# Two-layer hybrid-attention transformer with dense and routed expert feed-forward

A Trainium2 kernel in raw Bass, and a series of changes to it. Each change is traced through the code, then its result is given.

Each of two layers runs `mixer`, which combines softmax attention, retention and attention over a memory; a dense feed-forward follows the first layer and eight routed experts follow the second. Weights arrive in nine raw slots, ACT and DVE split each load into a high and a low part in one of three split slots, and PE multiplies with both parts. `landed`, `hi_ready`, `lo_ready` and `weights_used` carry a load from its arrival to its release. PE transposes activations into PSUM, DVE scales them, and ACT and DVE split them through `turned`, `turn_scaled`, `turn_hi` and `turn_lo`. The eight PSUM banks are shared by PE, ACT and DVE, and counted semaphores keep the engines apart on each bank.

## The inputs

The reference program's inputs, by name, type and shape:

~~~text
x: float32 [1, 256, 1024]
mem: float32 [1, 256, 1024]
attn_norm_g: float32 [2, 1024]
w_in: float32 [2, 1024, 2564]
forget_bias: float32 [2, 4]
fox_q_norm_g: float32 [2, 64]
fox_k_norm_g: float32 [2, 64]
mem_q_norm_g: float32 [2, 64]
mem_k_norm_g: float32 [2, 64]
mem_norm_g: float32 [2, 1024]
w_mem_kv: float32 [2, 1024, 512]
out_norm_g: float32 [2, 1024]
w_out: float32 [2, 1024, 1024]
ffn_norm_g: float32 [2, 1024]
dense_w_gate: float32 [1, 1024, 2752]
dense_w_up: float32 [1, 1024, 2752]
dense_w_down: float32 [1, 2752, 1024]
router_w: float32 [1, 1024, 8]
expert_w_gate: float32 [1, 8, 1024, 2752]
expert_w_up: float32 [1, 8, 1024, 2752]
expert_w_down: float32 [1, 8, 2752, 1024]
~~~

## The kernel

This version passes the check below. Parts that the changes do not touch are left out, as marked.

~~~python
from contextlib import ExitStack
import numpy as np
import concourse.bass as bass
from concourse import mybir
F32 = mybir.dt.float32
F32R = mybir.dt.float32r
BF16 = mybir.dt.bfloat16
I32 = mybir.dt.int32
U32 = mybir.dt.uint32
ACT = mybir.ActivationFunctionType
ALU = mybir.AluOpType
AX = mybir.AxisListType
P = 128
SEQ, D = 256, 1024
NB = SEQ // P
KT = D // P
DEPTH = 2
RH, RDV = 4, 128
DH = 64
H = 4
QK = H * DH
EPS = 1e-6
SCALE = DH ** -0.5
D_FF = 2752
E_ = 8
W = 512
LAST = D_FF - (D_FF // W - 1) * W
CH = [W] * (D_FF // W - 1) + [-(-LAST // 256) * 128, LAST - -(-LAST // 256) * 128]
C0 = [sum(CH[:c]) for c in range(len(CH))]
assert all(256 < n <= W for n in CH)
NCH = len(CH)
RAW, SPLIT = 9, 3
SLOT = 2080
LPC = 6
assert (LPC * NCH) % RAW == 0 and RAW % SPLIT == 0
NEG = -1e30
RQ, RV, RG, FQ, FV, FF, MQ = 0, 512, 1024, 1536, 2048, 2304, 2308
G_ATT, G_FFN, G_OUT, G_MEM = 0, 16, 32, 48
G_FQ, G_FK, G_MQ, G_MK = 64, 66, 68, 70
BIAS, ROUT = 72, 80
NPAR = ROUT + KT * E_
T_ID = 0
T_DEC = T_ID + P
T_COS = T_DEC + 4 * SEQ
T_SIN = T_COS + NB * 32
T_TRI = T_SIN + NB * 32
T_ONE = T_TRI + P
T_MASK = T_ONE + P
T_IOTA = T_MASK + P
NTAB = T_IOTA + P
AR_AUG, AR_FV, AR_RQK, AR_RV = 0, 1056, 1568, 2592
AR_FT, AR_MQT, AR_PF, AR_PT = 3616, 5664, 6176, 8224
NAR = AR_PT + 1536
HEAD_AT = [0, 2, 1, 3]
def loads_of_trunk():
    out = [("kv", l, h) for l in range(DEPTH) for h in range(2)]
    for l in range(DEPTH):
        out += [("in", l, FQ, W, h) for h in range(2)]
        out += [("in", l, FV, QK + H, None), ("in", l, MQ, QK, None)]
        out += [("in", l, c, W, h) for c in (RQ, RV, RG) for h in range(2)]
        out += [("out", l, h) for h in range(4)]
        if l == 0:
            for c in range(NCH):
                out += [("gate", c, h) for h in range(2)]
                down = [("down", c - 1, h) for h in range(2) if c]
                up = [("up", c, h) for h in range(2)]
                out += up + down if c == NCH - 1 else down + up
            out += [("down", NCH - 1, h) for h in range(2)]
    return out
LOADS = loads_of_trunk()
MOE0 = len(LOADS)
MOE_LOADS = E_ * NCH * LPC
LAYER_LOADS = 14
KV0, IN0 = 0, 4
DENSE0 = IN0 + LAYER_LOADS
IN1 = DENSE0 + NCH * LPC
def build(nc, x, mem, w_in, w_mem_kv, w_out, dwg, dwu, dwd, ewg, ewu, ewd, par, tab, out):
    with ExitStack() as ctx:
        def sb(name, shape, dt=F32):
            return ctx.enter_context(nc.sbuf_tensor(name, shape, dt))
        sems = {}
        def sem(name):
            if name not in sems:
                sems[name] = ctx.enter_context(nc.semaphore("s_" + name))
            return sems[name]
# ... lines 86 to 117 left out
        ps = ctx.enter_context(nc.psum_tensor("ps", [P, 8, W], F32))
        with nc.sbuf_tensor("arena", [P, NAR], F32) as arena:
# ... lines 120 to 180 left out
        def source_of(n):
# ... lines 182 to 190 left out
            return ffn_source(dwg[0], dwu[0], dwd[0], *kind)
        def moe_order(first):
            return [("gate", 0), ("gate", 1), ("up", 0), ("up", 1)] + ([] if first else [("down", 0), ("down", 1)])
        PAIR = 2 * NCH * LPC
        def first_of(it, par, c):
            return isinstance(it, int) and par == 0 and c == 0
        def moe_number(rnd, it, par, c, j):
# ... lines 198 to 201 left out
        def landed(eng, n, it=0):
            eng.wait_ge(sem(f"landed{n % RAW}"), counted(16 * (n // RAW + 1), it, PAIR // RAW * 16))
        def used(eng, n, it=0):
            eng.wait_ge(sem("weights_used"), counted(n + 1, it))
        def split_hi(eng, n, shape, it=0):
# ... lines 207 to 210 left out
            eng.activation(whi[0:rows, n % SPLIT, 0:k * cols], raw[0:rows, n % RAW, 0:k * cols],
                           ACT.Copy).then_inc(sem("hi_ready"), 1)
        def split_lo(eng, n, shape, it=0):
            eng.wait_ge(sem("hi_ready"), counted(n + 1, it))
# ... lines 215 to 226 left out
        def moe_stages(rnd, it):
            out = []
            for par in range(2):
                for c in range(NCH):
                    for j, (kind, h) in enumerate(moe_order(first_of(it, par, c))):
                        out.append((par, c, j, moe_number(rnd, it, par, c, j),
                                    ffn_shape(kind, (c - 1) % NCH if kind == "down" else c, h)))
            return out
        def split_pair(split, eng, rnd, it, after):
            loads = moe_stages(rnd, it)
            if not (isinstance(it, int) and rnd == 0):
                for _, _, _, n, shape in loads[:SPLIT]:
                    split(eng, n, shape, it)
            for i, (par, c, j, n, _) in enumerate(loads):
                after(par, c, moe_order(first_of(it, par, c))[j], n)
                if i + SPLIT < len(loads):
                    split(eng, loads[i + SPLIT][3], loads[i + SPLIT][4], it)
        FLUSH = [ffn_shape("down", NCH - 1, h) for h in range(2)]
        TURNS = {"mem0": 0, "mem1": 1, "att0": 2, "out0": 3, "ffn0": 4, "att1": 5, "out1": 6, "ffn1": 7}
        TURNED = {name: i for i, name in enumerate(n for n in TURNS if n != "mem1")}
        X_ADDED = {"ffn0": 0, "att1": NB, "ffn1": 2 * NB}
        SCALED = {"att0": 0, "ffn0": 1, "att1": 2, "ffn1": 3}
        UNITS = [(u % NB, u // NB) for u in range(2 * NB)]
        def turn_bank(name, u):
            return (0 if name == "att1" else 4) + u
        def stationary(name):
            if name != "mem1":
                return sthi, stlo
            return (t[:, :, :].rearrange("p b (k t) -> p b k t", k=KT) for t in (tokhi, toklo))
        GAIN = {"mem0": G_MEM, "mem1": G_MEM + KT, "att0": G_ATT, "att1": G_ATT + KT, "out0": G_OUT,
                "out1": G_OUT + KT, "ffn0": G_FFN, "ffn1": G_FFN + KT}
        SQ = {name: i for i, name in enumerate(
            ("fqk0", "mq0", "mk", "fo0", "ro0", "mo0", "fqk1", "mq1", "fo1", "ro1", "mo1"))}
        DENSE_UNITS = NB * NCH
# ... lines 261 to 304 left out
        def _(pe):
# ... lines 306 to 312 left out
            def stat(b, k):
                return sthi[:, b, k, :], stlo[:, b, k, :]
            def turn(name, units=range(4)):
                for u in units:
                    b, half = UNITS[u]
                    src = xres if name in X_ADDED or name == "att0" else tok
                    if name == "mem0":
                        pe.wait_ge(sem(f"mem_in{b}"), 16)
                    elif name == "att0":
                        pe.wait_ge(sem("x_in"), 16)
                        pe.wait_ge(sem("turn_scaled"), 4 * TURNS["mem1"] + u + 1)
                    elif name in X_ADDED:
                        pe.wait_ge(sem("x_added"), X_ADDED[name] + b + 1)
                    elif half == 0:
                        pe.wait_ge(sem("ret_rows"), NB * int(name[-1]) + b + 1)
                    else:
                        pe.wait_ge(sem("mem_rows"), NB * int(name[-1]) + b + 1)
                    for k in range(4):
                        d0 = (half * 4 + k) * P
                        last = pe.transpose(ps[:, turn_bank(name, u), k * P:(k + 1) * P], src[:, b, d0:d0 + P], ident)
                    last.then_inc(sem("turned"), 1)
            def turned_in(name, u):
                pe.wait_ge(sem("turn_lo"), 4 * TURNS[name] + u + 1)
# ... lines 336 to 357 left out
            def mixer(l, n):
# ... lines 359 to 372 left out
                pe.matmul(sum1, tri, logf[:, 1], start=True, stop=False)
                pe.matmul(sum1, ones, logf[:, 0], start=False, stop=True).then_inc(sem("logf_summed"), 1)
                pe.wait_ge(sem("fqk_rows"), v)
                project(n + 6, 0, W, 2)
# ... lines 377 to 455 left out
                for b in range(NB):
                    pe.wait_ge(sem("m_exp"), NB * l + b + 1)
                    transposes(lambda i: ps[:, 2 + 2 * b + i // 4, (i % 4) * P:(i % 4 + 1) * P],
                               [pm[b][:, HEAD_AT[h], j * P:(j + 1) * P] for h in range(H) for j in range(NB)])\
                        .then_inc(sem("m_pturned"), 1)
                pe.wait_ge(sem("m_pT"), NB * v)
                for b in range(NB):
                    for h in range(H):
                        dst = ps[:, 6, b * QK + h * DH:b * QK + (h + 1) * DH]
                        for j in range(NB):
                            last = pe.matmul(dst, mpT[b][:, 2 * h + j, :], mval[:, l, j, h * DH:(h + 1) * DH],
                                             start=(j == 0), stop=(j == NB - 1))
                last.then_inc(sem("m_valued"), 1)
                for q in range(4):
                    m = n + 10 + q
                    if q < 2:
                        turn(f"out{l}", (2 * q, 2 * q + 1))
                    pe.wait_ge(sem("lo_ready"), m + 1)
                    for b in range(NB):
                        turned_in(f"out{l}", NB * (q // 2) + b)
                        for k in range(2):
                            for half in range(2):
                                last = product(ps[:, 2 * b + half, :], P, stat(b, 2 * q + k), m, k, 2, D,
                                               half * W, (half + 1) * W, start=(q == 0 and k == 0), stop=(q == 3 and k == 1))
                        if q == 3 and b == 0:
                            last.then_inc(sem("block_summed"), 1)
                    last.then_inc(sem("weights_used"), 1)
            def widths(kind, n, it, c, h, nb, par, bank, unit, fresh=None):
                pe.wait_ge(sem("lo_ready"), counted(n + 1, it))
                for b in range(nb):
                    if fresh:
                        turned_in(fresh, NB * h + b)
                    if h == 0 and unit + b >= nb:
                        pe.wait_ge(sem("silu_done" if kind == "gate" else "hidden_ready"),
                                   counted(unit + b - nb + 1, it, 2 * NCH))
                    for k in range(4):
                        last = product(ps[:, bank + b, 0:CH[c]], P, stat(b if nb > 1 else par, 4 * h + k), n, k, 4,
                                       CH[c], 0, CH[c], start=(h == 0 and k == 0), stop=(h == 1 and k == 3))
                last.then_inc(sem("weights_used"), 1)
            def turn_hidden(it, c, nb, bank, unit):
                for b in range(nb):
                    pe.wait_ge(sem("hidden_ready"), counted(unit + b + 1, it, 2 * NCH))
                    if unit + b >= nb:
                        pe.wait_ge(sem("hid_lo"), counted(unit + b - nb + 1, it, 2 * NCH))
                    for k in range(-(-CH[c] // P)):
                        f = min(P, CH[c] - k * P)
                        last = pe.transpose(ps[0:f, bank + b, k * P:(k + 1) * P], hid[:, b, k * P:k * P + f], ident)
                    last.then_inc(sem("hid_turned"), 1)
            def down(n, it, c, h, nb, unit, start, stop):
                pe.wait_ge(sem("lo_ready"), counted(n + 1, it))
                rows, nk, _ = ffn_shape("down", c, h)
                for b in range(nb):
                    if h == 0:
                        pe.wait_ge(sem("hid_lo"), counted(unit + b + 1, it, 2 * NCH))
                    for k in range(nk):
                        kk = 2 * h + k
                        for half in range(2):
                            last = product(ps[:, 4 + 2 * b + half, :], rows,
                                           (hidhi[0:rows, b, kk, :], hidlo[0:rows, b, kk, :]), n, k, nk, D,
                                           half * W, (half + 1) * W, start=(start and h == 0 and k == 0),
                                           stop=(stop and h == 1 and k == nk - 1))
                    if stop and h == 1 and b < nb - 1:
                        last.then_inc(sem("block_summed"), 1)
                last.then_inc(sem("weights_used"), 1)
            mixer(0, IN0)
            turn("ffn0")
            n = DENSE0
            for c in range(NCH):
                fresh = "ffn0" if c == 0 else None
                widths("gate", n, 0, c, 0, NB, 0, 0, NB * c, fresh)
                if c:
                    turn_hidden(0, c - 1, NB, 2, NB * (c - 1))
                widths("gate", n + 1, 0, c, 1, NB, 0, 0, NB * c, fresh)
                n += 2
                if 0 < c < NCH - 1:
                    for h in range(2):
                        down(n + h, 0, c - 1, h, NB, NB * (c - 1), c == 1, False)
                    n += 2
                if c == NCH - 1:
                    pe.wait_ge(sem("hid_lo"), NB * c)
                for h in range(2):
                    widths("up", n + h, 0, c, h, NB, 0, 2, NB * c)
                n += 2
            down(n, 0, NCH - 2, 0, NB, NB * (NCH - 2), False, False)
            turn_hidden(0, NCH - 1, NB, 2, NB * (NCH - 1))
            down(n + 1, 0, NCH - 2, 1, NB, NB * (NCH - 2), False, False)
            n += 2
            for h in range(2):
                down(n + h, 0, NCH - 1, h, NB, NB * (NCH - 1), False, True)
            turn("att1")
            mixer(1, IN1)
            turn("ffn1")
            pe.wait_ge(sem("router_lo"), 1)
            for k in range(KT):
                if k % (KT // 2) == 0:
                    for b in range(NB):
# ... lines 552 to 566 left out
            pe.matmul(total, ones, sel[:, 0], start=True, stop=False)
            pe.matmul(total, ones, sel[:, 1], start=False, stop=True).then_inc(sem("ranked"), 1)
            def turn_onehot(k, it):
                pe.wait_ge(sem("onehot_ready"), counted(k + 1, it, 2))
                if k:
# ... lines 572 to 584 left out
            def gather(k, it, half):
# ... lines 586 to 589 left out
                transposes(lambda t: ps[:, 3, t * P:(t + 1) * P],
                           [tok[:, 0, (4 * half + t) * P:(4 * half + t + 1) * P] for t in range(4)])\
                    .then_inc(sem("gathered"), 1)
            def scatter(k, it, par, b):
                pe.wait_ge(sem("out_copied"), counted(k + 1, it, 2))
                if 2 * k + b:
# ... lines 596 to 601 left out
            def expert_pair(rnd, it):
                for par in range(2):
                    k = rnd * E_ + par
                    before = not (isinstance(it, int) and par == 0)
                    for c in range(NCH):
                        u = DENSE_UNITS + k * NCH + c
                        def at(j):
                            return moe_number(rnd, it, par, c, j)
                        if c == 0:
                            pe.wait_ge(sem("gathered_lo"), counted(2 * k + 2, it, 4))
                        for h in range(2):
                            widths("gate", at(h), it, c, h, 1, par, 0, u)
                        if c or before:
                            turn_hidden(it, (c - 1) % NCH, 1, 1, u - 1)
                        if c == 2:
                            if before:
                                scatter(k - 1, it, 1 - par, 1)
                            turn_onehot(k + 1, it)
                        for h in range(2):
                            widths("up", at(2 + h), it, c, h, 1, par, 2, u)
                        if c == 1 and before:
                            scatter(k - 1, it, 1 - par, 0)
                        if c in (2, 3):
                            collect(k + 1, it, c - 2)
                        if c == 4:
                            gather(k + 1, it, 0)
                        if c == 1 and (k or not isinstance(it, int)):
                            pe.wait_ge(sem("out_copied"), counted(k, it, 2))
                        if c or before:
                            for h in range(2):
                                down(at(4 + h), it, (c - 1) % NCH, h, 1, u - 1, c == 1, c == 0)
                        if c == 4:
                            gather(k + 1, it, 1)
# ... lines 635 to 657 left out
        def _(act):
            own = [0]
            def then(ins):
                own[0] += 1
                ins.then_inc(sem("act_step"), 1)
                act.wait_ge(sem("act_step"), own[0])
            def step(n):
                ahead(split_hi, act, n)
            def turn(name, units=range(4)):
                hi, _ = stationary(name)
                for u in units:
                    b, half = UNITS[u]
                    act.wait_ge(sem("turn_scaled"), 4 * TURNS[name] + u + 1)
                    act.activation(hi[:, b, 4 * half:4 * half + 4, :].rearrange("p k t -> p (k t)"), scaled[:, u % 2, :],
                                   ACT.Copy).then_inc(sem("turn_hi"), 1)
            def by_row(dst, src, func, scales):
                for b in range(NB):
                    last = act.activation(dst[:, b], src[:, b], func, scale=scales[:, b:b + 1])
                return last
            def squares(name, dst, src, scales=None):
                if SQ[name]:
                    act.wait_ge(sem("sq_summed"), SQ[name])
                if scales is None:
                    act.activation(dst, src, ACT.Square).then_inc(sem("sq_done"), 1)
                else:
                    by_row(dst, src, ACT.Square, scales).then_inc(sem("sq_done"), 1)
            def memory_values(l):
                act.wait_ge(sem("mem_scale"), 1)
                used(act, KV0 + 2 * l + 1)
                by_row(mem_rows[l], ps[:, 2 * l:2 * l + 2, 0:QK], ACT.Copy, mem_scale)
                by_row(mval[:, l, :, :], ps[:, 2 * l:2 * l + 2, QK:2 * QK], ACT.Copy, mem_scale).then_inc(sem("kv_copied"), 1)
            def memory_squares():
                act.wait_ge(sem("kv_copied"), DEPTH)
# ... lines 691 to 707 left out
            def mixer(l, n):
                v = l + 1
                step(n)
                step(n + 1)
                act.wait_ge(sem("row_scale"), SCALED[f"att{l}"] + 1)
                squares(f"fqk{l}", sq_early[:, :, :], ps[:, 0:2, :], row_scale)
                step(n + 2)
                act.wait_ge(sem("z_ready"), v)
                then(act.activation(st[:, 88:96], st[:, 80:88], ACT.Exp, scale=-1.0))
                act.activation(st[:, 96:104], st[:, 88:96], ACT.Ln, bias=1.0).then_inc(sem("ln_done"), 1)
                step(n + 3)
                squares(f"mq{l}", sq_early[:, :, 0:QK], ps[:, 6:8, 0:QK], row_scale)
                if l == 0:
                    memory_squares()
                step(n + 4)
                step(n + 5)
                step(n + 6)
                act.wait_ge(sem("f_turned"), v)
                act.activation(fT[0:66, H:2 * H, :].rearrange("p h t -> p (h t)"),
                               ps[0:66, 6:8, :].rearrange("p c t -> p (c t)"), ACT.Copy,
                               scale=prm[0:66, G_FK + l:G_FK + l + 1]).then_inc(sem("f_T"), 1)
                act.wait_ge(sem("r_turned"), v)
                act.activation(rT.rearrange("p c t -> p (c t)"), ps[:, 2:4, :].rearrange("p c t -> p (c t)"), ACT.Copy)\
                    .then_inc(sem("r_T"), 1)
                by_row(rval[:, :, :], ps[:, 0:2, :], ACT.Copy, row_scale).then_inc(sem("rv_copied"), 1)
                def exps(b, src, dst, at, maxed, done):
                    act.wait_ge(sem(maxed), NB * l + b + 1)
                    for a in range(H):
                        c = at + b * H + a
                        last = act.activation(dst[:, a, :], src(a), ACT.Exp, bias=st[:, c:c + 1],
                                              accum_out=st[:, c + 8:c + 9])
                    last.then_inc(sem(done), 1)
                exps(0, lambda a: ps[:, 4, a * P:(a + 1) * P], pf0, 32, "f_max", "f_exp")
                exps(1, lambda a: ps[:, 5 + a // 2, (a % 2) * SEQ:(a % 2 + 1) * SEQ], pf1, 32, "f_max", "f_exp")
                step(n + 7)
                step(n + 8)
                used(act, n + 9)
                by_row(yret, ps[:, 0:2, :], ACT.Silu, row_scale).then_inc(sem("gate_silu"), 1)
                act.wait_ge(sem("f_pturned"), NB * l + 1)
                act.activation(fpT0.rearrange("p h t -> p (h t)"), ps[:, 4, :], ACT.Copy).then_inc(sem("f_pT"), 1)
                exps(0, lambda a: ps[:, 2 + a // 2, (a % 2) * SEQ:(a % 2 + 1) * SEQ], pm[0], 48, "m_max", "m_exp")
                step(n + 9)
                act.wait_ge(sem("f_out"), v)
                squares(f"fo{l}", scaled[:, :, 0:QK], yfox)
                exps(1, lambda a: ps[:, 4 + a // 2, (a % 2) * SEQ:(a % 2 + 1) * SEQ], pm[1], 48, "m_max", "m_exp")
                act.wait_ge(sem("r_valued"), v)
                squares(f"ro{l}", scaled[:, :, :], ps[:, 0:2, :])
                for b in range(NB):
                    act.wait_ge(sem("m_pturned"), NB * l + b + 1)
                    act.activation(mpT[b].rearrange("p h t -> p (h t)"),
                                   ps[:, 2 + 2 * b:4 + 2 * b, :].rearrange("p c t -> p (c t)"), ACT.Copy)\
                        .then_inc(sem("m_pT"), 1)
                turn(f"out{l}", (0, 1))
                act.wait_ge(sem("m_out"), v)
                squares(f"mo{l}", scaled[:, :, 0:QK], ymem)
                turn(f"out{l}", (2, 3))
                for q in range(3):
                    step(n + 10 + q)
                next_turn(f"ffn{l}", n + 13)
            def next_turn(name, n):
                used(act, n)
                turn(name)
                for b in range(NB):
                    last = act.activation(tok[:, b, :], xres[:, b, :], ACT.Square, accum_out=sum_sq[:, b:b + 1])
                last.then_inc(sem("x_squared"), 1)
                step(n)
            def silus(it, c, nb, bank, unit):
                for b in range(nb):
                    if unit + b >= nb:
                        act.wait_ge(sem("hidden_ready"), counted(unit + b - nb + 1, it, 2 * NCH))
                    scale = row_scale[:, b:b + 1] if nb > 1 else 1.0
                    act.activation(sil[:, b, 0:CH[c]], ps[:, bank + b, 0:CH[c]], ACT.Silu, scale=scale)\
                        .then_inc(sem("silu_done"), 1)
            def hidden_hi(it, c, nb, bank, unit):
                for b in range(nb):
                    act.wait_ge(sem("hid_turned"), counted(unit + b + 1, it, 2 * NCH))
                    full, rest = CH[c] // P, CH[c] % P
                    last = act.activation(hidhi[:, b, 0:full, :].rearrange("p k t -> p (k t)"), ps[:, bank + b, 0:full * P],
                                          ACT.Copy)
                    if rest:
                        last = act.activation(hidhi[0:rest, b, full, :], ps[0:rest, bank + b, full * P:(full + 1) * P], ACT.Copy)
                    last.then_inc(sem("hid_hi"), 1)
            mixer(0, IN0)
            n = DENSE0
            act.wait_ge(sem("row_scale"), SCALED["ffn0"] + 1)
            for c in range(NCH):
                step(n)
                if c:
                    hidden_hi(0, c - 1, NB, 2, NB * (c - 1))
                used(act, n + 1)
                silus(0, c, NB, 0, NB * c)
                step(n + 1)
                for i in range(4 if 0 < c < NCH - 1 else 2):
                    step(n + 2 + i)
                n += LPC if 0 < c < NCH - 1 else 4
            step(n)
            used(act, n + 1)
            hidden_hi(0, NCH - 1, NB, 2, NB * (NCH - 1))
            step(n + 1)
            n += 2
            step(n)
            next_turn("att1", n + 1)
            mixer(1, IN1)
            act.wait_ge(sem("logits_summed"), 1)
            act.activation(hid[0:E_, 0, 0:SEQ], ps[0:E_, 0, 0:SEQ], ACT.Copy).then_inc(sem("logits_copied"), 1)
            act.wait_ge(sem("row_scale"), SCALED["ffn1"] + 1)
            by_row(tokhi[:, :, :], xres[:, :, :], ACT.Copy, row_scale).then_inc(sem("rows_hi"), 1)
            act.wait_ge(sem("top_two"), 1)
            act.activation(st[:, 108:110], st[:, 106:108], ACT.Exp).then_inc(sem("gate_exp"), 1)
# ... lines 817 to 820 left out
            def rows_copy(k, it, half):
                act.wait_ge(sem("collected"), counted(2 * k + half + 1, it, 4))
                if half == 0 and (k or not isinstance(it, int)):
                    act.wait_ge(sem("gathered"), counted(2 * k, it, 4))
                act.activation(tok[:, 0, half * W:(half + 1) * W], ps[:, 3, :], ACT.Copy).then_inc(sem("rows_copied"), 1)
            def gathered_hi(k, it, par, half):
                act.wait_ge(sem("gathered_scaled"), counted(2 * k + half + 1, it, 4))
                act.activation(sthi[:, par, 4 * half:4 * half + 4, :].rearrange("p k t -> p (k t)"), scaled[:, half, :],
                               ACT.Copy).then_inc(sem("gathered_hi"), 1)
            def out_copy(k, it):
                if k or not isinstance(it, int):
                    act.wait_ge(sem("scattered"), counted(2 * k, it, 4))
                act.activation(outhi[:, :], ps[:, 4:6, :].rearrange("p c n -> p (c n)"), ACT.Copy).then_inc(sem("out_hi"), 1)
            def expert_pair(rnd, it):
                def after(par, c, what, n):
                    k = rnd * E_ + par
                    u = DENSE_UNITS + k * NCH + c
                    before = not (isinstance(it, int) and par == 0)
                    if what in (("gate", 1), ("down", 1)) and (what[0] == "gate" or c == 0):
                        used(act, n, it)
                    if what == ("gate", 1):
                        silus(it, c, 1, 0, u)
                        if c or before:
                            hidden_hi(it, (c - 1) % NCH, 1, 1, u - 1)
                    if c == 2 and what == ("up", 0):
                        onehot_out(k + 1, it, 1 - par)
                    if what == ("down", 1) and c in (2, 3):
                        rows_copy(k + 1, it, c - 2)
                    if (c, what) in ((4, ("down", 1)), (5, ("up", 0))):
                        gathered_hi(k + 1, it, 1 - par, c - 4)
                    if what == ("down", 1) and c == 0:
                        out_copy(k - 1, it)
                split_pair(split_hi, act, rnd, it, after)
            def expert_round(rnd):
                expert_pair(rnd, 0)
# ... lines 856 to 875 left out
        def _(dve):
            own = [0]
            def then(ins):
                own[0] += 1
                ins.then_inc(sem("dve_step"), 1)
                dve.wait_ge(sem("dve_step"), own[0])
            def step(n):
                ahead(split_lo, dve, n)
            def flat(t):
                return t.rearrange("p k t -> p (k t)")
            def scale_unit(src, gain, half, dst, done):
                g = prm[:, gain + 4 * half:gain + 4 * half + 4].unsqueeze(2).to_broadcast([P, 4, P])
                dve.tensor_tensor(dst.rearrange("p (k t) -> p k t", k=4), src.rearrange("p (k t) -> p k t", k=4),
                                  g, ALU.mult).then_inc(sem(done), 1)
            def turn(name, units=range(4)):
                _, to = stationary(name)
                hi, _ = stationary(name)
                def lo(u):
                    b, half = UNITS[u]
                    dve.wait_ge(sem("turn_hi"), 4 * TURNS[name] + u + 1)
                    dve.tensor_tensor(flat(to[:, b, 4 * half:4 * half + 4, :]), scaled[:, u % 2, :],
                                      flat(hi[:, b, 4 * half:4 * half + 4, :]).bitcast(F32), ALU.subtract)\
                        .then_inc(sem("turn_lo"), 1)
                for u in units:
                    g = 4 * TURNS[name] + u
                    dve.wait_ge(sem("turned"), 4 * TURNED.get(name, 0) + u + 1)
                    if g >= 2:
                        dve.wait_ge(sem("turn_lo"), g - 1)
                    scale_unit(ps[:, turn_bank(name, u), :], GAIN[name], UNITS[u][1], scaled[:, u % 2, :], "turn_scaled")
                    if u > units[0]:
                        lo(u - 1)
                lo(units[-1])
            def inverse_rms(n, width, y, x=None):
# ... lines 909 to 919 left out
                return last
            def row_scales(src, dst, done, count, after):
                dve.wait_ge(sem("turn_lo"), 4 * (TURNS[after] + 1))
                for b in range(NB):
                    then(dve.tensor_tensor_reduce(out=scaled[:, :, :].rearrange("p a n -> p (a n)"), in0=src[:, b, :],
# ... lines 925 to 932 left out
            def head_scales(name, sq, width, hh, rows=None):
                dve.wait_ge(sem("sq_done"), SQ[name] + 1)
                dve.tensor_reduce(st[:, 0:NB * hh].rearrange("p (b h) -> p b h", b=NB),
                                  sq.rearrange("p b (h d) -> p b h d", d=width), AX.X, ALU.add)\
                    .then_inc(sem("sq_summed"), 1)
                dve.wait_ge(sem("sq_summed"), SQ[name] + 1)
                then(inverse_rms(NB * hh, width, st[:, 16:16 + NB * hh]))
                r = st[:, 16:16 + NB * hh].rearrange("p (b h) -> p b h", b=NB)
                if rows is not None:
                    then(dve.tensor_tensor(r, r, rows[:, :].unsqueeze(2).to_broadcast([P, NB, hh]), ALU.mult))
                return r
            def by_head(dst, src, scales, width):
                hh = scales.shape[2]
                return dve.tensor_tensor(dst if len(dst.shape) == 4 else dst.rearrange("p b (h d) -> p b h d", d=width),
                                         src.rearrange("p b (h d) -> p b h d", d=width),
                                         scales.unsqueeze(3).to_broadcast([P, NB, hh, width]), ALU.mult)
            def memory_keys():
# ... lines 950 to 955 left out
                for l in range(DEPTH):
                    r = st[:, 16 + 8 * l:24 + 8 * l].rearrange("p (b h) -> p b h", b=NB)
                    last = by_head(mem_rows[l], mem_rows[l], r, DH)
                last.then_inc(sem("mk_normed"), 1)
            def memory_turned():
                dve.wait_ge(sem("mk_turned"), 1)
                for l in range(DEPTH):
                    last = dve.tensor_scalar(flat(mkT[:, l, :, :]), ps[:, 2 + l, :], prm[:, G_MK + l:G_MK + l + 1], None,
                                             ALU.mult)
                last.then_inc(sem("mk_T"), 1)
            def next_turn(name, n, banks, late=None):
                count = (n == DENSE0 - 1, n == IN1 - 1, n == MOE0 - 1).index(True)
                for b in range(NB):
                    if b:
                        used(dve, n)
                    else:
                        dve.wait_ge(sem("block_summed"), count + 1)
                    at = banks + 2 * b
                    dve.tensor_tensor(xres[:, b, :], xres[:, b, :], flat(ps[:, at:at + 2, :]), ALU.add)\
                        .then_inc(sem("x_added"), 1)
                turn(name)
                if late is not None:
                    step(late)
                dve.wait_ge(sem("x_squared"), count + 1)
                inverse_rms(NB, D, row_scale[:, :], sum_sq[:, :]).then_inc(sem("row_scale"), 1)
                dve.wait_ge(sem("row_scale"), SCALED[name] + 1)
                if n < MOE0 - 1:
                    step(n)
            dve.wait_ge(sem("params"), 16)
            turn("mem0")
            split_lo(dve, 0, shape_of(0))
            split_lo(dve, 1, shape_of(1))
# ... lines 988 to 1005 left out
            def mixer(l, n):
# ... lines 1007 to 1012 left out
                then(dve.tensor_scalar(r[:, :, 0:H], r[:, :, 0:H], SCALE, None, ALU.mult))
                by_head(aug[:, :, :, 0:DH], ps[:, 0:2, :], r, DH).then_inc(sem("fqk_rows"), 1)
                z, az = (st[:, a:a + 8] for a in (72, 80))
                pair = lambda t: t.rearrange("p (b h) -> p b h", b=NB)
# ... lines 1017 to 1028 left out
                r = head_scales(f"mq{l}", sq_early[:, :, 0:QK], DH, H, row_scale)
                by_head(ymem, ps[:, 6:8, 0:QK], r, DH).then_inc(sem("mq_rows"), 1)
                step(n + 4)
                step(n + 5)
# ... lines 1033 to 1051 left out
                def maxima(b, src, at, scored, done):
                    dve.wait_ge(sem(scored), NB * l + b + 1)
                    c = at + b * H
                    dve.tensor_reduce(st[:, c:c + H], src, AX.X, ALU.max, negate=True).then_inc(sem(done), 1)
# ... lines 1056 to 1064 left out
                if l == 0:
                    memory_turned()
                dve.wait_ge(sem("f_pturned"), NB * l + 2)
                dve.tensor_copy(flat(fpT1), flat(ps[:, 5:7, :])).then_inc(sem("f_pT"), 1)
                maxima(0, ps[:, 2:4, :].rearrange("p c (h k) -> p (c h) k", h=2), 48, "m_scored", "m_max")
                def weigh(dst, bank, at):
                    s, r = (st[:, a:a + 8].rearrange("p (b h) -> p b h", b=NB) for a in (at + 8, 112))
                    then(dve.reciprocal(r, s))
                    return by_head(dst, ps[:, bank, :].rearrange("p (b d) -> p b d", b=NB), r, DH)
                dve.wait_ge(sem("f_valued"), v)
                weigh(yfox, 7, 32 + 0).then_inc(sem("f_out"), 1)
                maxima(1, ps[:, 4:6, :].rearrange("p c (h k) -> p (c h) k", h=2), 48, "m_scored", "m_max")
                dve.wait_ge(sem("r_scored"), 2 * l + 1)
                dve.tensor_tensor(flat(rpT0), flat(ps[:, 0:2, :]), flat(decay), ALU.mult).then_inc(sem("r_decayed"), 1)
                dve.wait_ge(sem("r_scored"), 2 * l + 2)
                dve.tensor_tensor(rpT1.rearrange("p (c h) i -> p c h i", c=2),
                                  ps[:, 6:8, 0:2 * P].rearrange("p c (h i) -> p c h i", h=2),
                                  decay[:, :, 0:P].rearrange("p (c h) i -> p c h i", c=2), ALU.mult).then_inc(sem("r_decayed"), 1)
                r = head_scales(f"fo{l}", scaled[:, :, 0:QK], DH, H)
                by_head(yfox, yfox, r, DH)
                step(n + 9)
                r = head_scales(f"ro{l}", scaled[:, :, :], RDV, RH)
                then(by_head(rqk, ps[:, 0:2, :], r, RDV))
                for b in range(NB):
                    dve.tensor_tensor(yret[:, b], yret[:, b], rqk[:, b, :], ALU.mult).then_inc(sem("ret_rows"), 1)
                turn(f"out{l}", (0, 1))
                dve.wait_ge(sem("m_valued"), v)
                ins = weigh_mem(ps[:, 6, :])
                ins.then_inc(sem("m_out"), 1)
                r = head_scales(f"mo{l}", scaled[:, :, 0:QK], DH, H)
                for b in range(NB):
                    dve.tensor_tensor(ymem[:, b, :].rearrange("p (h d) -> p h d", d=DH),
                                      ymem[:, b, :].rearrange("p (h d) -> p h d", d=DH),
                                      r[:, b, :].unsqueeze(2).to_broadcast([P, H, DH]), ALU.mult)\
# ... lines 1099 to 1103 left out
            def weigh_mem(src):
                s = st[:, 56:64].rearrange("p (b c h) -> p b h c", b=NB, c=2)
                r = st[:, 112:120].rearrange("p (b h c) -> p b h c", b=NB, c=2)
                then(dve.reciprocal(r, s))
                return by_head(ymem, src.rearrange("p (b d) -> p b d", b=NB),
                               st[:, 112:120].rearrange("p (b h) -> p b h", b=NB), DH)
            def hidden(it, c, nb, bank, unit):
                for b in range(nb):
                    dve.wait_ge(sem("silu_done"), counted(unit + b + 1, it, 2 * NCH))
                    if unit + b >= nb:
                        dve.wait_ge(sem("hid_turned"), counted(unit + b - nb + 1, it, 2 * NCH))
                    up = ps[:, bank + b, 0:CH[c]]
                    if nb > 1:
                        hidden = dve.scalar_tensor_tensor(out=hid[:, b, 0:CH[c]], in0=up, scalar=row_scale[:, b:b + 1],
                                                          in1=sil[:, b, 0:CH[c]], op0=ALU.mult, op1=ALU.mult)
                    else:
                        hidden = dve.tensor_tensor(hid[:, b, 0:CH[c]], up, sil[:, b, 0:CH[c]], ALU.mult)
                    hidden.then_inc(sem("hidden_ready"), 1)
            def hidden_lo(it, c, nb, bank, unit):
                for b in range(nb):
                    dve.wait_ge(sem("hid_hi"), counted(unit + b + 1, it, 2 * NCH))
                    full, rest = CH[c] // P, CH[c] % P
                    last = dve.tensor_tensor(flat(hidlo[:, b, 0:full, :]), ps[:, bank + b, 0:full * P],
                                             flat(hidhi[:, b, 0:full, :]).bitcast(F32), ALU.subtract)
                    if rest:
                        last = dve.tensor_tensor(hidlo[0:rest, b, full, :], ps[0:rest, bank + b, full * P:(full + 1) * P],
                                                 hidhi[0:rest, b, full, :].bitcast(F32), ALU.subtract)
                    last.then_inc(sem("hid_lo"), 1)
            mixer(0, IN0)
            n = DENSE0
            for c in range(NCH):
                step(n)
                if c:
                    hidden_lo(0, c - 1, NB, 2, NB * (c - 1))
                step(n + 1)
                rest = 4 if 0 < c < NCH - 1 else 2
                n += 2 + rest
                for i in range(rest):
                    if i == rest - 1:
                        used(dve, n - 1)
                        hidden(0, c, NB, 2, NB * c)
                    step(n - rest + i)
            step(n)
            hidden_lo(0, NCH - 1, NB, 2, NB * (NCH - 1))
            step(n + 1)
            n += 2
            next_turn("att1", n + 1, 4, n)
            mixer(1, IN1)
            dve.wait_ge(sem("logits"), 1)
            lg = st[:, 0:NB * E_].rearrange("p (b e) -> p b e", b=NB)
            then(by_row(lg, ps[:, 1, 0:NB * E_].rearrange("p (b e) -> p b e", b=NB), row_scale))
            for b in range(NB):
                last = dve.max(mx[:, b, :], lg[:, b, :])
            then(last)
            for b in range(NB):
                last = dve.max_index(mi[:, b, :], mx[:, b, :], lg[:, b, :])
# ... lines 1160 to 1215 left out
            def out_rest(k, it):
                dve.wait_ge(sem("out_hi"), counted(k + 1, it, 2))
                dve.tensor_tensor(outlo[:, :], flat(ps[:, 4:6, :]), outhi[:, :].bitcast(F32), ALU.subtract).then_inc(sem("out_copied"), 1)
            def scatter_add(k, e, it, b):
                dve.wait_ge(sem("scattered"), counted(2 * k + b + 1, it, 4))
# ... lines 1221 to 1225 left out
            def expert_pair(rnd, it):
                def after(par, c, what, n):
                    k = rnd * E_ + par
                    u = DENSE_UNITS + k * NCH + c
# ... lines 1230 to 1308 left out
_INS = ["x", "mem", "w_in", "w_mem_kv", "w_out", "dense_w_gate", "dense_w_up", "dense_w_down",
        "expert_w_gate", "expert_w_up", "expert_w_down"]
def kernel(**inputs):
# ... lines 1312 to 1318 left out
    args = [nc.dram_tensor(n, a.shape, F32, kind="ExternalInput").ap() for n, a in arrays.items()]
    args.append(nc.dram_tensor("out_x", (1, SEQ, D), F32, kind="ExternalOutput").ap())
# ... lines 1321 to 1324 left out
~~~

## The check

Each version is built for the chip and then run in the instruction-level simulator with its race detector on. The run must end, and the outputs must be finite and agree with the reference within bounds. A version can fail by a data race (a PSUM bank conflict among them), a semaphore race, a deadlock, NaN or inf, wrong values, a read of memory that it has not written, or a refusal by the build. The simulator fills memory that was never written with NaN and refuses most reads of bytes that still belong to an earlier tile.

## Change 1, to the kernel above

This one passes the check and is taken as given; a later change starts from it.

~~~diff
--- before.py
+++ after.py
@@ -468,8 +468,8 @@
                 last.then_inc(sem("m_valued"), 1)
                 for q in range(4):
                     m = n + 10 + q
-                    if q < 2:
-                        turn(f"out{l}", (2 * q, 2 * q + 1))
+                    if q % 2 == 0:
+                        turn(f"out{l}", range(q, q + 2))
                     pe.wait_ge(sem("lo_ready"), m + 1)
                     for b in range(NB):
                         turned_in(f"out{l}", NB * (q // 2) + b)
@@ -752,11 +752,9 @@
                 exps(1, lambda a: ps[:, 4 + a // 2, (a % 2) * SEQ:(a % 2 + 1) * SEQ], pm[1], 48, "m_max", "m_exp")
                 act.wait_ge(sem("r_valued"), v)
                 squares(f"ro{l}", scaled[:, :, :], ps[:, 0:2, :])
-                for b in range(NB):
-                    act.wait_ge(sem("m_pturned"), NB * l + b + 1)
-                    act.activation(mpT[b].rearrange("p h t -> p (h t)"),
-                                   ps[:, 2 + 2 * b:4 + 2 * b, :].rearrange("p c t -> p (c t)"), ACT.Copy)\
-                        .then_inc(sem("m_pT"), 1)
+                act.wait_ge(sem("m_pturned"), NB * l + 1)
+                act.activation(mpT[0].rearrange("p h t -> p (h t)"), ps[:, 2:4, :].rearrange("p c t -> p (c t)"), ACT.Copy)\
+                    .then_inc(sem("m_pT"), 1)
                 turn(f"out{l}", (0, 1))
                 act.wait_ge(sem("m_out"), v)
                 squares(f"mo{l}", scaled[:, :, 0:QK], ymem)
@@ -801,10 +799,10 @@
                     step(n + 2 + i)
                 n += LPC if 0 < c < NCH - 1 else 4
             step(n)
+            step(n + 1)
             used(act, n + 1)
+            n += 2
             hidden_hi(0, NCH - 1, NB, 2, NB * (NCH - 1))
-            step(n + 1)
-            n += 2
             step(n)
             next_turn("att1", n + 1)
             mixer(1, IN1)
@@ -1071,6 +1069,7 @@
                     s, r = (st[:, a:a + 8].rearrange("p (b h) -> p b h", b=NB) for a in (at + 8, 112))
                     then(dve.reciprocal(r, s))
                     return by_head(dst, ps[:, bank, :].rearrange("p (b d) -> p b d", b=NB), r, DH)
+                step(n + 9)
                 dve.wait_ge(sem("f_valued"), v)
                 weigh(yfox, 7, 32 + 0).then_inc(sem("f_out"), 1)
                 maxima(1, ps[:, 4:6, :].rearrange("p c (h k) -> p (c h) k", h=2), 48, "m_scored", "m_max")
@@ -1082,11 +1081,12 @@
                                   decay[:, :, 0:P].rearrange("p (c h) i -> p c h i", c=2), ALU.mult).then_inc(sem("r_decayed"), 1)
                 r = head_scales(f"fo{l}", scaled[:, :, 0:QK], DH, H)
                 by_head(yfox, yfox, r, DH)
-                step(n + 9)
+                dve.wait_ge(sem("m_pturned"), NB * l + 2)
+                dve.tensor_copy(flat(mpT[1]), flat(ps[:, 4:6, :])).then_inc(sem("m_pT"), 1)
                 r = head_scales(f"ro{l}", scaled[:, :, :], RDV, RH)
-                then(by_head(rqk, ps[:, 0:2, :], r, RDV))
-                for b in range(NB):
-                    dve.tensor_tensor(yret[:, b], yret[:, b], rqk[:, b, :], ALU.mult).then_inc(sem("ret_rows"), 1)
+                then(by_head(sq_early[:, :, :], ps[:, 0:2, :], r, RDV))
+                for b in range(NB):
+                    dve.tensor_tensor(yret[:, b], yret[:, b], sq_early[:, b, :], ALU.mult).then_inc(sem("ret_rows"), 1)
                 turn(f"out{l}", (0, 1))
                 dve.wait_ge(sem("m_valued"), v)
                 ins = weigh_mem(ps[:, 6, :])
@@ -1144,9 +1144,9 @@
                         hidden(0, c, NB, 2, NB * c)
                     step(n - rest + i)
             step(n)
-            hidden_lo(0, NCH - 1, NB, 2, NB * (NCH - 1))
             step(n + 1)
             n += 2
+            hidden_lo(0, NCH - 1, NB, 2, NB * (NCH - 1))
             next_turn("att1", n + 1, 4, n)
             mixer(1, IN1)
             dve.wait_ge(sem("logits"), 1)
~~~

## Change 2, to the kernel above

~~~diff
--- before.py
+++ after.py
@@ -1082,11 +1082,12 @@
                                   decay[:, :, 0:P].rearrange("p (c h) i -> p c h i", c=2), ALU.mult).then_inc(sem("r_decayed"), 1)
                 r = head_scales(f"fo{l}", scaled[:, :, 0:QK], DH, H)
                 by_head(yfox, yfox, r, DH)
-                step(n + 9)
+                dve.wait_ge(sem("m_pturned"), NB * l + 2)
+                dve.tensor_copy(flat(mpT[1]), flat(ps[:, 4:6, :])).then_inc(sem("m_pT"), 1)
                 r = head_scales(f"ro{l}", scaled[:, :, :], RDV, RH)
-                then(by_head(rqk, ps[:, 0:2, :], r, RDV))
-                for b in range(NB):
-                    dve.tensor_tensor(yret[:, b], yret[:, b], rqk[:, b, :], ALU.mult).then_inc(sem("ret_rows"), 1)
+                then(by_head(sq_early[:, :, :], ps[:, 0:2, :], r, RDV))
+                for b in range(NB):
+                    dve.tensor_tensor(yret[:, b], yret[:, b], sq_early[:, b, :], ALU.mult).then_inc(sem("ret_rows"), 1)
                 turn(f"out{l}", (0, 1))
                 dve.wait_ge(sem("m_valued"), v)
                 ins = weigh_mem(ps[:, 6, :])
~~~

The change puts a DVE copy of `ps[:, 4:6, :]` into `mpT[1]` where `step(n + 9)` stood, and sends the scaled retention rows to `sq_early` instead of `rqk`. Two things are to be checked: whether DVE still runs every `split_lo` that PE's `lo_ready` waits count, and whether `mpT[1]` has one writer per layer, so that `m_pT` at `NB * v` means both copies are done.

`step(n + 9)` is gone from DVE, and the copy in its place splits no weights. PE asks for `lo_ready` at `m + 1` before each `out` load, one count per load, so DVE falls one low part short in every layer. PE meets that fault inside the loop over `q`, whose first products need ACT's `turn(f"out{l}", (0, 1))`. The copies below come before that turn on ACT.

ACT's loop over `b` is untouched. At b = 1 it waits for `m_pturned` at `NB * l + 2` and copies banks 4 and 5 into `mpT[1]`. DVE now waits for the same count and copies `ps[:, 4:6, :]` into the same `mpT[1]`. That buffer has two writers, and `m_pT` gets three increments where `NB * v` allows two.

ACT's preceding link to DVE is `sq_summed` in `squares`, 4 in layer 0, which `head_scales(f"fo{l}", ...)` raises before the DVE copy. One PE increment releases both engines, unordered, onto bank 4. The Trainium skill's PSUM page states that even two reads collide there and can return wrong data.

Verdict: it fails with a data race.

Result: the version failed with a data race.

~~~text
PsumBankConflict: PSUM bank conflict (core 0): Activation READ(ps) and the earlier DVE READ(ps) both use PSUM bank 4, partitions 0-31, and nothing orders them: the earlier instruction is DVE instruction #175 and engine Activation is only synchronized with DVE instructions through #160. Two engines may not access one 2048-byte PSUM bank within the same 32-partition quadrant at the same time, reads included and whether or not their bytes overlap (here partitions 0-127 on DVE and 0-127 on Activation): the bank is one single-ported RAM per partition and the hardware does not arbitrate. On trn2 the NEFF runs to completion and NRT reports TRAINIUM_NC_ERROR_TYPE_PSUM_COLLISION (NRT_EXEC_COMPLETED_WITH_ERR, code 1004), a colliding read can return corrupted data and a colliding Activation or DVE write is mostly dropped; measured for every pairing of a PE write, an Activation read or write and a DVE read or write in one block, clean across quadrants and across banks. Order the two with a semaphore wait, or put them on different banks. (neuron-cc's scheduler fences such pairs, in a pass concourse does not run; Tile serializes the accesses to each PSUM bank.)
[cut]
~~~

## Change 3, on top of change 1

This one passes the check and is taken as given; a later change starts from it.

~~~diff
--- before.py
+++ after.py
@@ -62,9 +62,9 @@
         if l == 0:
             for c in range(NCH):
                 out += [("gate", c, h) for h in range(2)]
-                down = [("down", c - 1, h) for h in range(2) if c]
-                up = [("up", c, h) for h in range(2)]
-                out += up + down if c == NCH - 1 else down + up
+                if c:
+                    out += [("down", c - 1, h) for h in range(2)]
+                out += [("up", c, h) for h in range(2)]
             out += [("down", NCH - 1, h) for h in range(2)]
     return out
 LOADS = loads_of_trunk()
@@ -238,9 +238,9 @@
                 for _, _, _, n, shape in loads[:SPLIT]:
                     split(eng, n, shape, it)
             for i, (par, c, j, n, _) in enumerate(loads):
-                after(par, c, moe_order(first_of(it, par, c))[j], n)
                 if i + SPLIT < len(loads):
                     split(eng, loads[i + SPLIT][3], loads[i + SPLIT][4], it)
+                after(par, c, moe_order(first_of(it, par, c))[j], n)
         FLUSH = [ffn_shape("down", NCH - 1, h) for h in range(2)]
         TURNS = {"mem0": 0, "mem1": 1, "att0": 2, "out0": 3, "ffn0": 4, "att1": 5, "out1": 6, "ffn1": 7}
         TURNED = {name: i for i, name in enumerate(n for n in TURNS if n != "mem1")}
@@ -527,19 +527,14 @@
                     turn_hidden(0, c - 1, NB, 2, NB * (c - 1))
                 widths("gate", n + 1, 0, c, 1, NB, 0, 0, NB * c, fresh)
                 n += 2
-                if 0 < c < NCH - 1:
+                if c:
                     for h in range(2):
                         down(n + h, 0, c - 1, h, NB, NB * (c - 1), c == 1, False)
                     n += 2
-                if c == NCH - 1:
-                    pe.wait_ge(sem("hid_lo"), NB * c)
                 for h in range(2):
                     widths("up", n + h, 0, c, h, NB, 0, 2, NB * c)
                 n += 2
-            down(n, 0, NCH - 2, 0, NB, NB * (NCH - 2), False, False)
             turn_hidden(0, NCH - 1, NB, 2, NB * (NCH - 1))
-            down(n + 1, 0, NCH - 2, 1, NB, NB * (NCH - 2), False, False)
-            n += 2
             for h in range(2):
                 down(n + h, 0, NCH - 1, h, NB, NB * (NCH - 1), False, True)
             turn("att1")
@@ -792,16 +787,11 @@
                 step(n)
                 if c:
                     hidden_hi(0, c - 1, NB, 2, NB * (c - 1))
-                used(act, n + 1)
+                step(n + 1)
                 silus(0, c, NB, 0, NB * c)
-                step(n + 1)
-                for i in range(4 if 0 < c < NCH - 1 else 2):
+                for i in range(4 if c else 2):
                     step(n + 2 + i)
-                n += LPC if 0 < c < NCH - 1 else 4
-            step(n)
-            step(n + 1)
-            used(act, n + 1)
-            n += 2
+                n += LPC if c else 4
             hidden_hi(0, NCH - 1, NB, 2, NB * (NCH - 1))
             step(n)
             next_turn("att1", n + 1)
@@ -961,7 +951,7 @@
                     last = dve.tensor_scalar(flat(mkT[:, l, :, :]), ps[:, 2 + l, :], prm[:, G_MK + l:G_MK + l + 1], None,
                                              ALU.mult)
                 last.then_inc(sem("mk_T"), 1)
-            def next_turn(name, n, banks, late=None):
+            def next_turn(name, n, banks):
                 count = (n == DENSE0 - 1, n == IN1 - 1, n == MOE0 - 1).index(True)
                 for b in range(NB):
                     if b:
@@ -972,8 +962,6 @@
                     dve.tensor_tensor(xres[:, b, :], xres[:, b, :], flat(ps[:, at:at + 2, :]), ALU.add)\
                         .then_inc(sem("x_added"), 1)
                 turn(name)
-                if late is not None:
-                    step(late)
                 dve.wait_ge(sem("x_squared"), count + 1)
                 inverse_rms(NB, D, row_scale[:, :], sum_sq[:, :]).then_inc(sem("row_scale"), 1)
                 dve.wait_ge(sem("row_scale"), SCALED[name] + 1)
@@ -1136,18 +1124,14 @@
                 if c:
                     hidden_lo(0, c - 1, NB, 2, NB * (c - 1))
                 step(n + 1)
-                rest = 4 if 0 < c < NCH - 1 else 2
-                n += 2 + rest
-                for i in range(rest):
-                    if i == rest - 1:
-                        used(dve, n - 1)
-                        hidden(0, c, NB, 2, NB * c)
-                    step(n - rest + i)
+                for i in range(4 if c else 2):
+                    step(n + 2 + i)
+                n += LPC if c else 4
+                used(dve, n - 1)
+                hidden(0, c, NB, 2, NB * c)
+            hidden_lo(0, NCH - 1, NB, 2, NB * (NCH - 1))
             step(n)
-            step(n + 1)
-            n += 2
-            hidden_lo(0, NCH - 1, NB, 2, NB * (NCH - 1))
-            next_turn("att1", n + 1, 4, n)
+            next_turn("att1", n + 1, 4)
             mixer(1, IN1)
             dve.wait_ge(sem("logits"), 1)
             lg = st[:, 0:NB * E_].rearrange("p (b e) -> p b e", b=NB)
~~~

## Change 4, on top of change 3

~~~diff
--- before.py
+++ after.py
@@ -616,6 +616,10 @@
                             widths("up", at(2 + h), it, c, h, 1, par, 2, u)
                         if c == 1 and before:
                             scatter(k - 1, it, 1 - par, 0)
+                        if c == 1:
+                            turn_onehot(k + 1, it)
+                        if c == 2 and before:
+                            scatter(k - 1, it, 1 - par, 1)
                         if c in (2, 3):
                             collect(k + 1, it, c - 2)
                         if c == 4:
@@ -830,7 +834,7 @@
                         silus(it, c, 1, 0, u)
                         if c or before:
                             hidden_hi(it, (c - 1) % NCH, 1, 1, u - 1)
-                    if c == 2 and what == ("up", 0):
+                    if c == 1 and what == (("down", 0) if c or before else ("up", 1)):
                         onehot_out(k + 1, it, 1 - par)
                     if what == ("down", 1) and c in (2, 3):
                         rows_copy(k + 1, it, c - 2)
~~~

The change adds PE calls of `turn_onehot` at `c == 1` and of the second `scatter` at `c == 2`, both after the up matmuls, and moves ACT's `onehot_out` to chunk 1. Two things are to be checked: whether each expert turns its one-hot and scatters each half exactly once, as the semaphore counts assume, and whether `onehot_ready` arrives without needing splits that ACT issues after `onehot_out`.

The diff adds PE calls and removes none. The block `if c == 2:` ahead of the up matmuls still calls `turn_onehot(k + 1, it)` and the second `scatter`. Each one-hot that `expert_pair` turns is therefore turned at `c == 1` and again at `c == 2`, with equal arguments and into the same part of PSUM. The second half is scattered twice too, against two per expert in `counted(2 * k, it, 4)`. That fault needs `before`, so the first expert's doubled turn is met first.

`onehot_ready` cannot separate the turns, because the first call already reached `counted(k + 1, it, 2)`. No wait inside `turn_onehot` can stand for `onehot_out(k + 1, ...)`, since the first call passes the same waits before that copy has data.

Between the calls PE runs the downs issued at `c == 1`, chunk 2's gates and `turn_hidden` of chunk 1. The last of these loads is split before `after` of `("down", 0)`, where `onehot_out` stands. `silu_done`, `hidden_ready` and `hid_lo` rest on ACT work in `after` of `("gate", 1)` of chunk 1, ahead of `onehot_out`. PE's second transpose thus writes the PSUM bank that ACT is reading, an unordered collision.

Verdict: it fails with a data race.

Result: the version failed with a data race.

~~~text
PsumBankConflict: PSUM bank conflict (core 0): PE WRITE(ps) and the earlier Activation READ(ps) both use PSUM bank 3, partitions 0-31, and nothing orders them: the earlier instruction is Activation instruction #234 and engine PE is only synchronized with Activation instructions through #233. Two engines may not access one 2048-byte PSUM bank within the same 32-partition quadrant at the same time, reads included and whether or not their bytes overlap (here partitions 0-127 on Activation and 0-127 on PE): the bank is one single-ported RAM per partition and the hardware does not arbitrate. On trn2 the NEFF runs to completion and NRT reports TRAINIUM_NC_ERROR_TYPE_PSUM_COLLISION (NRT_EXEC_COMPLETED_WITH_ERR, code 1004), a colliding read can return corrupted data and a colliding Activation or DVE write is mostly dropped; measured for every pairing of a PE write, an Activation read or write and a DVE read or write in one block, clean across quadrants and across banks. Order the two with a semaphore wait, or put them on different banks. (neuron-cc's scheduler fences such pairs, in a pass concourse does not run; Tile serializes the accesses to each PSUM bank.)
[cut]
~~~

## Change 5, to the kernel above

~~~diff
--- before.py
+++ after.py
@@ -468,8 +468,8 @@
                 last.then_inc(sem("m_valued"), 1)
                 for q in range(4):
                     m = n + 10 + q
-                    if q < 2:
-                        turn(f"out{l}", (2 * q, 2 * q + 1))
+                    if q % 2 == 0:
+                        turn(f"out{l}", range(q, q + 2))
                     pe.wait_ge(sem("lo_ready"), m + 1)
                     for b in range(NB):
                         turned_in(f"out{l}", NB * (q // 2) + b)
~~~

The change makes PE issue the `out` transposes of units 2 and 3 at `q == 2` instead of `q == 1`, leaving units 0 and 1 at `q == 0`. Two things are to be checked: whether the products at `q == 1` need no unit beyond 0 and 1, and whether the splits that PE needs before `q == 2` are issued before ACT and DVE wait on units 2 and 3.

With `q % 2 == 0`, PE calls `turn` with `range(0, 2)` at `q == 0` and `range(2, 4)` at `q == 2`, so the units keep their order and each `turned` count its meaning. At `q == 1` the guard `turned_in(f"out{l}", NB * (q // 2) + b)` names units 0 and 1. The operands `stat(b, 2 * q + k)` are chunks 2 and 3. `UNITS` gives half 0 to units 0 and 1, which fill chunks 0 to 3, so no chunk of half 1 is read before `q == 2`. Those later transposes go to banks 6 and 7, while the products use banks 0 to 3.

Before `q == 2` PE now needs `lo_ready` at n + 11 and n + 12, which means loads n + 10 and n + 11. `split_pair` skips `loads[:SPLIT]` in the first pair of its first round, because the trunk's steps run three loads ahead; `step(n + 9)` thus splits load n + 12. ACT issues it before both of its `out` turns. DVE issues it before `turn(f"out{l}", (0, 1))` and everything queued behind that. PE therefore reaches `q == 2`, and its transposes release the waits on units 2 and 3.

Verdict: it passes the check.

Result: the version passed the check.
